# A change to a kernel

A Trainium2 kernel in raw Bass. Each change is traced through the code before it is run; then its result is given, and at the end why.

## The inputs

From the reference program:

~~~python
D_MODEL = 1024
BATCH = 1
SEQ = 4096
DEPTH = 1
CHUNK = 64
EPS = 1e-6
DN_HEADS = 4
DN_HEAD_DIM = 128
DN_WIDTH = DN_HEADS * DN_HEAD_DIM
CONV_K = 4
SW_HEADS = 8
SW_KV_HEADS = 2
SW_GROUP = SW_HEADS // SW_KV_HEADS
SW_HEAD_DIM = 64
SW_WIDTH = SW_HEADS * SW_HEAD_DIM
SW_KV_WIDTH = SW_KV_HEADS * SW_HEAD_DIM
WINDOW = 128
WINDOW_CHUNKS = WINDOW // CHUNK
ROPE_THETA = 10000.0
D_MIX = DN_WIDTH + SW_WIDTH
IN_SPLITS = (DN_WIDTH, DN_WIDTH, DN_WIDTH, DN_WIDTH, DN_HEADS, DN_HEADS,
             SW_WIDTH, SW_KV_WIDTH, SW_KV_WIDTH, SW_WIDTH)
IN_COLS = int(sum(IN_SPLITS))
IN_OFFSETS = [int(o) for o in np.cumsum(IN_SPLITS)[:-1]]
kernel_name = "hybrid_gated_deltanet_swa_sink_sandwich"
_drawn_inputs = setup_inputs
def setup_inputs(seed: int = 0) -> dict:
    key = jax.random.key(seed)
    ks = jax.random.split(key, 12)
    x = jax.random.normal(ks[0], (BATCH, SEQ, D_MODEL), jnp.float32)
    pre_norm_w = 1.0 + 0.05 * jax.random.normal(ks[1], (DEPTH, D_MODEL), jnp.float32)
    w_in = jax.random.normal(ks[2], (DEPTH, D_MODEL, IN_COLS), jnp.float32) * D_MODEL ** -0.5
    conv_w = jax.random.normal(ks[3], (DEPTH, CONV_K, 3 * DN_WIDTH), jnp.float32) * CONV_K ** -0.5
    a_init = jax.random.uniform(ks[4], (DEPTH, DN_HEADS), jnp.float32, 1.0, 16.0)
    dn_a_log = jnp.log(a_init)
    dt = jnp.exp(jax.random.uniform(ks[5], (DEPTH, DN_HEADS), jnp.float32,
                                    np.log(1e-3), np.log(1e-1)))
    dn_dt_bias = dt + jnp.log(-jnp.expm1(-dt))
    dn_out_norm_w = 1.0 + 0.05 * jax.random.normal(ks[6], (DEPTH, DN_HEAD_DIM), jnp.float32)
    sw_sinks = 0.5 * jax.random.normal(ks[7], (DEPTH, SW_HEADS), jnp.float32)
    w_out = jax.random.normal(ks[8], (DEPTH, D_MIX, D_MODEL), jnp.float32) * D_MIX ** -0.5
    post_norm_w = 1.0 + 0.05 * jax.random.normal(ks[9], (DEPTH, D_MODEL), jnp.float32)
    return {"x": x, "pre_norm_w": pre_norm_w, "w_in": w_in, "conv_w": conv_w,
            "dn_a_log": dn_a_log, "dn_dt_bias": dn_dt_bias, "dn_out_norm_w": dn_out_norm_w,
            "sw_sinks": sw_sinks, "w_out": w_out, "post_norm_w": post_norm_w}
def setup_inputs(seed=0):
    import zlib
    import numpy as np
    out = dict(_drawn_inputs(seed))
    spreads = {}
    factors = {'sw_sinks': 64.0}
    for name, (base, spread) in spreads.items():
        noise = np.random.default_rng([zlib.crc32(name.encode()), seed]).standard_normal(out[name].shape)
        drawn = base * np.exp(spread * noise) if base else spread * noise
        out[name] = __import__('jax').numpy.asarray(drawn.astype(out[name].dtype))
    for name, factor in factors.items():
        out[name] = (out[name] * factor).astype(out[name].dtype)
    return out
~~~

## The kernel

This version passes the check below. Parts that the changes do not touch are left out, as marked.

~~~python
from contextlib import ExitStack
import concourse.bass as bass
from concourse import mybir
ALU = mybir.AluOpType
ACT = mybir.ActivationFunctionType
AX_X = mybir.AxisListType.X
F32 = mybir.dt.float32
F16 = mybir.dt.float16
I32 = mybir.dt.int32
RMAX = bass.bass_isa.ReduceOp.max
TOK = 128
CHUNK = 64
EPS = 1e-6
DN_HEADS = 4
SW_HEADS = 8
DH_B = 64
LEVELS = 7
BASE = 4
BLOCK = 2 ** BASE
GATE_LINKS = 15
BASE_LINKS = 2 * (BLOCK - 1)
NEG = -1e30
MIX_TOP = 60000.0
X_SCALE = 2.0 ** 10
SERIES = [1.0 / (2 * n + 1) for n in range(8)]
COL_Q, COL_K, COL_V, COL_QB, COL_KVB, COL_ZA, COL_ZB = 0, 512, 1024, 1536, 2048, 2312, 2824
KV = 264
FILL_ZA, FILL_V, FILL_KVB, FILL_QB, FILL_K, FILL_ZB, FILL_Q = range(7)
FILL_COL = {FILL_ZA: COL_ZA, FILL_V: COL_V, FILL_ZB: COL_ZB, FILL_K: COL_K, FILL_Q: COL_Q}
PIECES = [(f, b) for f in range(7) for b in range({FILL_KVB: 2}.get(f, 4))]
GROUP = {FILL_Q: 0, FILL_K: 1, FILL_V: 2}
FIRST_BANK = {FILL_V: 6, FILL_KVB: 7, FILL_K: 4, FILL_QB: 1, FILL_ZA: 0, FILL_ZB: 5, FILL_Q: 3}
FIRST_ORDER = list(FIRST_BANK)
FIRST_USER = [FILL_QB, FILL_ZA]
EARLY = 8
W_SUMMED = 2176
OUT_ORDER = (4, 5, 6, 7, 0, 1, 2, 3)
LOW_PARTS = 4
class Nth:
    def __init__(self, sem, per, at):
        self.sem, self.per, self.at = sem, per, at
def done(eng, event, tile):
    if isinstance(tile, int) and tile < 0:
        return
    if isinstance(event, Nth):
        eng.wait_ge(event.sem, tile * event.per + (event.at + 1))
    else:
        eng.wait_ge(event, tile + 1)
def build(nc, x, pre_norm_w, w_in, conv_w, dn_a_log, dn_dt_bias, dn_out_norm_w, sw_sinks, w_out,
          post_norm_w, const32, const16, rotary, out):
    _, SEQ, D = x.shape
    COLS = w_in.shape[2]
    NT = SEQ // TOK
    NC = D // 128
    assert NT % 2 == 0 and COL_ZB + 512 == COLS and COL_KVB + KV == COL_ZA
    with ExitStack() as ctx:
        def sb(name, shape, dt=F32):
            return ctx.enter_context(nc.sbuf_tensor(name, shape, dt))
        def sem(name):
            return ctx.enter_context(nc.semaphore(name))
        def sems(name, n):
            return [sem(f"{name}{i}") for i in range(n)]
        bank = [ctx.enter_context(nc.psum_tensor(f"bank{i}", [128, 512], F32)) for i in range(8)]
        w_raw = sb("w_raw", [128, NC + 1, COLS])
        w_half = w_raw[:, :, :].bitcast(F16).rearrange("p c (s n) -> p c s n", s=2)
        spare = w_raw[:, NC, :]
        gate_a = [spare[:, 512 * i:512 * i + 512].rearrange("p (h n) -> p h n", h=4) for i in range(2)]
        gate_b = spare[:, 1024:1536].rearrange("p (h n) -> p h n", h=4)
        k_tail = spare[:, 1536:2048].rearrange("p (h n) -> p h n", h=4)
# ... lines 70 to 92 left out
        decay = sb("decay", [128, 4, 128])
        mt = sb("mt", [128, 4, 128])
        cw = sb("cw", [128, 4, 128])
        inv_t = sb("inv_t", [128, 4, 128])
# ... lines 97 to 111 left out
        y_out = sb("y_out", [128, D])
        m_block = x_in[:, 0:BLOCK * 4 * BLOCK].rearrange("p (j h n) -> p j h n", j=BLOCK, h=4)
        def w_out_half(c, m=1):
            slot = y_out[:, :] if m == 0 and c == OUT_ORDER[0] else w_o[:, (c - 1) % NC, :]
            return slot.bitcast(F16).rearrange("p (s n) -> p s n", s=2)
# ... lines 117 to 126 left out
        near_dram = nc.dram_tensor("near_scratch", (128, 4 * BLOCK), F32, kind="Internal").ap()
# ... lines 128 to 133 left out
        def xt_first(c):
            return (decay, mt)[c // 4][:, c % 4, :]
        def fill_bank(t, f):
            return bank[FIRST_BANK[f] if t == 0 else (t + f) % 2]
        def x_split(n):
            return x_half_1 if n == 1 else x_half
        def cut(at, n):
            return small[:, at:at + n]
# ... lines 142 to 153 left out
        row_max, sink_arg, row_sum = cut(146, 8), cut(154, 8), cut(162, 8)
        o_sq, o_arg, o_f = cut(170, 4), cut(174, 4), cut(178, 4)
        x_sq, x_arg, x_rs = cut(182, 1), cut(183, 1), cut(184, 1)
        y_sq, y_arg, y_rs = cut(185, 2), cut(187, 1), cut(188, 1)
# ... lines 158 to 165 left out
        const_loaded, x_loaded, rot_loaded, res_loaded, stored, wo_loaded, pw_loaded = (
            sem(n) for n in ("const_loaded", "x_loaded", "rot_loaded", "res_loaded",
                             "stored", "wo_loaded", "pw_loaded"))
# ... lines 169 to 172 left out
        wo_scale_ready, wo_hi_ready, wo_lo_ready, wo_ready, setup_turned, heads_loaded = (
            sem(n) for n in ("wo_scale_ready", "wo_hi_ready", "wo_lo_ready", "wo_ready", "setup_turned", "heads_loaded"))
# ... lines 175 to 208 left out
        qr_turned, kr_turned, q_t_ready, k_win_ready, v_win_ready, scores_ready = (
            sem(n) for n in ("qr_turned", "kr_turned", "q_t_ready", "k_win_ready", "v_win_ready",
                             "scores_ready"))
        soft_link, no_chunk, sub_ready, exp_ready, rsum_ready, soft_ready, soft_turned, soft_t_ready, pv_ready, \
            out_b_ready = (sem(n) for n in ("soft_link", "no_chunk", "sub_ready", "exp_ready", "rsum_ready", "soft_ready",
                                            "soft_turned", "soft_t_ready", "pv_ready", "out_b_ready"))
        ks_ready, rhs_ready, w_mm_ready, w_ready, qs_ready, qs_used, ds_ready, aw_ready, state_ready, o_ready = (
            sem(n) for n in ("ks_ready", "rhs_ready", "w_mm_ready", "w_ready", "qs_ready", "qs_used",
                             "ds_ready", "aw_ready", "state_ready", "o_ready"))
        o_sq_ready, o_link, o_arg_ready, o_f_ready, on_ready, o_turned, out_a_ready = (
            sem(n) for n in ("o_sq_ready", "o_link", "o_arg_ready", "o_f_ready", "on_ready", "o_turned",
                             "out_a_ready"))
        out_a_raw, out_a_high, out_b_raw, out_b_high = (
            sem(n) for n in ("out_a_raw", "out_a_high", "out_b_raw", "out_b_high"))
        y_ready, y_sq_ready, y_rs_ready, y_used, post_ready = (
            sem(n) for n in ("y_ready", "y_sq_ready", "y_rs_ready", "y_used", "post_ready"))
        def turned_x(eng, t):
            eng.wait_ge(xt_ready, NC + t)
        fill_used = {FILL_ZA: gate_a_ready, FILL_V: conv_in_ready[2], FILL_KVB: kv_raw_ready,
                     FILL_QB: q_raw_ready, FILL_ZB: gate_b_ready, FILL_K: conv_in_ready[1],
                     FILL_Q: conv_in_ready[0]}
        block = ctx.enter_context(nc.Block())
        def bc(ap, n):
            return ap.unsqueeze(2).broadcast_to([128, ap.shape[1], n])
        def over_heads(ap, h):
            return ap.unsqueeze(1).broadcast_to([128, h, ap.shape[1]])
        def over_heads2(ap):
            return ap.unsqueeze(1).broadcast_to([128, 4, ap.shape[1], ap.shape[2]])
        def halves(ap, lv, which):
            a = " h" if len(ap.shape) == 3 else ""
            ap = ap.rearrange(f"p{a} (b s m) -> p{a} b s m", s=2, m=2 ** lv)
            return ap[:, :, :, which, :] if a else ap[:, :, which, :]
        def mask_halves(ap, lv, which, h=4):
            a = halves(ap, lv, which)
            return a.unsqueeze(1).broadcast_to([128, h, a.shape[1], a.shape[2]])
        mask_t = bank[3][:, 0:64 * (LEVELS - 2)].bitcast(F16).rearrange("p (l n) -> p l n", n=128)
        def columns(flat_ap, lv):
            if lv == LEVELS - 2:
                return flat_ap.rearrange("p (q r) -> p q r", r=2 ** lv)
            return flat_ap.rearrange("p (q s r) -> p q s r", s=2, r=2 ** lv)
        def next_columns(lv, which, lo=0, hi=4):
            m = 2 ** lv
            if lv == LEVELS - 2:
                return t_top[:, lo:hi, m * which:m * which + m]
            v = t_buf[lv % 2].rearrange("p (s h n) -> p s h n", s=2, h=4)[:, :, lo:hi, :]
            return v.rearrange("p s h (q w r) -> p (h q) s w r", w=2, r=m)[:, :, :, which, :]
        def turned(lv):
            return bank[6 if lv < 4 else 4][:, 0:128]
        def t_even(lv):
            return t_buf[(lv - 1) % 2][:, 0:128]
        def t_odd(lv):
            return t_buf[(lv - 1) % 2][:, 128:256]
        def heads(b):
            return bank[b][:, :].rearrange("p (h n) -> p h n", h=4)
        def run_steps(eng, step):
            for t in range(NT + 1):
                step(t, t % 2, t > 0, t < NT, t < NT - 1)
        @block.sync
        def _(sp):
# ... lines 268 to 273 left out
            for c in range(NC):
                r = slice(128 * c, 128 * c + 128)
                for at, lo, hi in ((COL_Q, 0, 1536), (COL_ZA, 1536, 2048), (COL_QB, 2056, 2824),
                                   (COL_ZB, 2824, 3336), (COL_KVB + 256, 2048, 2056)):
                    sp.dma_start(w_raw[:, c + 1, at:at + hi - lo], w_in[0, r, lo:hi]).then_inc(w_loaded[c], 16)
            done(sp, xh_ready, 0)
# ... lines 280 to 282 left out
            def step(t, p, mix, proj, prep):
# ... lines 284 to 299 left out
                    sp.wait_ge(stored, m * 16)
                    sp.dma_start(y_out[:, :], x[0, bass.ds(m * TOK, TOK), :]).then_inc(res_loaded, 16)
                if not mix:
                    sp.wait_ge(w_hi_ready, 2 * NC)
                    sp.wait_ge(w_lo_ready, LOW_PARTS * NC)
                    done(sp, fill_ready[FILL_Q], 0)
                    sp.dma_start(post_w, post_norm_w.broadcast_to([128, D])).then_inc(pw_loaded, 16)
                if prep and mix:
                    done(sp, to_ready, m)
                    sp.dma_start(x_in[:, :], x[0, bass.ds((t + 1) * TOK, TOK), :]).then_inc(x_loaded, 16)
                if m == 0:
                    sp.wait_ge(wo_ready, 1)
                    sp.dma_start(y_out[:, :], x[0, 0:TOK, :]).then_inc(res_loaded, 16)
            run_steps(sp, step)
            done(sp, post_ready, NT - 1)
            sp.dma_start(out[0, bass.ds((NT - 1) * TOK, TOK), :], y_out[:, :]).then_inc(stored, 16)
            sp.wait_ge(stored, NT * 16)
        @block.tensor
        def _(pe):
            mm = nc.tensor.matmul
            pe.wait_ge(const_loaded, 5 * 16)
            nc.tensor.transpose(bank[2][:, 0:57], rows, ident[0:57, 0:57]).then_inc(setup_turned, 1)
            for lv in range(LEVELS - 2):
                last = nc.tensor.transpose(mask_t[:, lv, :], masks[:, lv, :], ident16)
            last.then_inc(setup_turned, 1)
            def turn_x(n):
                done(pe, xh_ready, n)
                done(pe, w_ready, n - 2)
                done(pe, o_ready, n - 2)
                for s in range(2):
                    if s:
                        done(pe, xl_ready, n - 1)
                    dst = bank[6 + s][:, :].bitcast(F16).rearrange("p (c n) -> p c n", c=NC)
                    for c in range(NC):
                        last = nc.tensor.transpose(dst[:, c, :], x_split(n)[:, s, 128 * c:128 * c + 128], ident16)
                last.then_inc(x_turned, 1)
            def first_fills():
                for c in range(NC):
                    pe.wait_ge(w_loaded[c], 80)
                    pe.wait_ge(xt_ready, c + 1)
                    for f in FIRST_ORDER[2:] + FIRST_ORDER[:2] if c == 0 else FIRST_ORDER:
                        if c == 0 and f in (FILL_V, FILL_KVB):
                            pe.wait_ge(xt_ready, 4 if f == FILL_V else NC)
                        if c == 0 and f == FILL_Q:
                            pe.wait_ge(mask_link, 1)
                        dst = bank[FIRST_BANK[f]]
                        if f in FILL_COL:
                            for b in range(4):
                                col = FILL_COL[f] + 128 * b
                                last = mm(dst[:, 128 * b:128 * b + 128], w_raw[:, c + 1, col:col + 128], xt_first(c),
                                          start=c + b == 0, stop=c == NC - 1 and b == 3)
                        else:
                            col, n_col = (COL_QB, 512) if f == FILL_QB else (COL_KVB, KV)
                            last = mm(dst[:, 0:n_col], xt_first(c), w_raw[:, c + 1, col:col + n_col],
                                      start=c == 0, stop=c == NC - 1)
                        if c == NC - 1:
                            last.then_inc(fill_ready[f], 1)
                    if c < NC - 1:
                        last.then_inc(w_used, 1)
                turn_tops(w_top[:, 0:2], 1)
                done(pe, conv_in_ready[2], 0)
                done(pe, kv_raw_ready, 0)
                turn_x(1)
            def turn_tops(tops, n):
                pe.wait_ge(tops_made, n)
                for i in range(tops.shape[1]):
                    last = nc.tensor.transpose(bank[2][:, 128 + 128 * i:256 + 128 * i],
                                               tops[:, i:i + 1].broadcast_to([128, 128]), ident)
                last.then_inc(tops_turned, 1)
            def step(t, p, mix, proj, prep):
# ... lines 370 to 372 left out
                def fill(n, ahead=False):
# ... lines 374 to 377 left out
                    while issued < (n if ahead else asked):
# ... lines 379 to 383 left out
                        if b == 0 and t == 1 and f < 2:
                            done(pe, fill_used[FIRST_USER[f]], 0)
                        elif b == 0:
                            done(pe, fill_used[(f - 2) % 7], t if f >= 2 else m)
                        if f in FILL_COL:
                            col = FILL_COL[f] + 128 * b
                            for c in range(NC):
                                for ws, xs in ((0, 0), (0, 1), (1, 0)):
                                    last = mm(dst[:, 128 * b:128 * b + 128], w_half[:, c, ws, col:col + 128],
                                              xt_half[:, xs, c, :], start=(c == 0 and ws + xs == 0),
                                              stop=(c == NC - 1 and ws == 1))
                        else:
                            col, n_col, per = (COL_QB, 512, NC // 4) if f == FILL_QB else (COL_KVB, KV, NC // 2)
                            for c in range(per * b, per * b + per):
                                for xs, ws in ((0, 0), (0, 1), (1, 0)):
                                    last = mm(dst[:, 0:n_col], xt_half[:, xs, c, :],
                                              w_half[:, c, ws, col:col + n_col], start=(c == 0 and ws + xs == 0),
                                              stop=(c == NC - 1 and xs == 1))
                        if (f, b + 1) not in PIECES:
                            last.then_inc(fill_ready[f], 1)
                def per_head(b, lhs, right, event=None, start=True, stop=True):
                    for h in range(4):
                        last = mm(bank[b][:, 128 * h:128 * h + 128], lhs[:, h, :],
                                  right[:, h, :] if len(right.shape) == 3 else right, start=start, stop=stop)
                    last.then_inc(event.sem if isinstance(event, Nth) else event, 1)
                def level_p(lv):
# ... lines 410 to 427 left out
                    for h in (0, 2, 1, 3):
                        at = 64 - 64 * (h // 2)
                        last = mm(bank[2][at:at + 64, 64 * (h % 2):64 * (h % 2) + 64], mt[0:64, h, 64:128],
                                  t_top[0:64, h, :], start=True, stop=True)
                    last.then_inc(p_turn[lv].sem, 1)
# ... lines 433 to 454 left out
                def gate_columns(t):
                    done(pe, g_ready, t)
                    done(pe, state_ready, t - 1)
                    mm(bank[2][:, 0:4], upper, g_tok, start=True, stop=True).then_inc(g_col_t, 1)
# ... lines 459 to 475 left out
                done(pe, w_ready, m - 1)
                done(pe, o_ready, m - 1)
                for h in range(4):
                    last = nc.tensor.transpose(heads(6)[:, h, :], k4[:, h, :], ident)
# ... lines 480 to 561 left out
                def project_out(chunks, src, begin, event=None):
                    for i, c in enumerate(chunks):
                        for xs, ws in ((0, 0), (0, 1), (1, 0)):
                            for n in range(2):
                                last = mm(bank[4 + n][:, :], src[:, xs, i, :],
                                          w_out_half(c, m)[:, ws, 512 * n:512 * n + 512],
                                          start=(begin and i == 0 and xs + ws == 0),
                                          stop=(not begin and i == len(chunks) - 1 and xs == 1))
                    if event is not None:
                        last.then_inc(event, 1)
# ... lines 572 to 578 left out
                for h in range(4):
                    last = nc.tensor.transpose(heads(3)[:, h, :], mt[:, h, :], ident)
                last.then_inc(o_turned, 1)
                if proj:
                    gate_columns(t)
# ... lines 584 to 597 left out
        def _(act):
# ... lines 599 to 602 left out
            def normalise(n):
                act.wait_ge(x_loaded, (n + 1) * 16)
                high = x_split(n)[:, 0, :]
                f(high, x_in[:, :], ACT.Square, accum_out=x_sq).then_inc(x_sq_ready, 1)
                done(act, x_rs_ready, n)
                f(x_first[:, :] if n == 0 else high, x_in[:, :], ACT.Identity, scale=x_rs).then_inc(xh_ready, 1)
            def copy_xt(n):
                done(act, x_turned, n)
                if n == 1:
                    act.wait_ge(w_range_ready, 1)
                else:
                    done(act, fill_ready[FILL_Q], n - 1)
                for s in range(2):
                    src = bank[6 + s][:, :].bitcast(F16).rearrange("p (c n) -> p c n", c=NC)
                    for c in range(NC):
                        last = f(xt_half[:, s, c, :], src[:, c, :], ACT.Identity, scale=x_factor[:, c:c + 1])
                last.then_inc(xt_ready, 1)
            def w_out_sums(part):
                act.wait_ge(wo_loaded, 16 * NC)
                for c in (2 * part, 2 * part + 1):
                    act.wait_ge(sums_ready, NC + c)
                    f(unread, w_o[:, c, :], ACT.Abs, accum_out=wo_sum[:, c:c + 1]).then_inc(sums_ready, 1)
            def w_out_high(i):
                if i:
                    act.wait_ge(wo_lo_ready, i)
                else:
                    act.wait_ge(wo_scale_ready, 1)
                    done(act, x_turned, 1)
                c = OUT_ORDER[i]
                f(w_out_half(c, 0)[:, 0, :], w_o[:, c, :], ACT.Identity, scale=wo_scale[:, c // 4:c // 4 + 1]).then_inc(
                    wo_hi_ready, 1)
            def conv_fill(t, p, fl):
                g = GROUP[fl]
                prev = {2: 0, 1: 2, 0: 1}[g]
                done(act, fill_ready[fl], t)
                done(act, conv_ready[prev], t - 1 if g == 2 else t)
                done(act, conv_in_ready[g], t - 1)
                if t == 1 and g == 2:
                    act.wait_ge(w_range_ready, 2)
                f(conv_in[:, :, 0:3], halo[:, 4 * g:4 * g + 4, :], ACT.Copy)
                new = fill_bank(t, fl)[:, :].rearrange("p (h n) -> p h n", h=4)
                f(conv_in[:, :, 3:3 + TOK], new, ACT.Copy).then_inc(halo_used, 1)
                done(act, Nth(halo_used, 3, {2: 0, 1: 1, 0: 2}[g]), t)
                f(halo[:, 4 * g:4 * g + 4, :], new[:, :, TOK - 3:TOK], ACT.Copy).then_inc(conv_in_ready[g], 1)
            def conv_tanh(t, g):
                prev = {2: 0, 1: 2, 0: 1}[g]
                done(act, conv_ready[g], t)
                done(act, qkv_ready[prev], t - 1 if g == 2 else t)
                f(tanh_c[:, :], qkv[:, 4 * g:4 * g + 4, :].rearrange("p h n -> p (h n)"), ACT.Tanh,
                  scale=0.5).then_inc(tanh_c_ready[g], 1)
            def tanh_gate(t, p, fl):
                done(act, fill_ready[fl], t)
                if fl == FILL_ZA:
                    done(act, gate_b_ready, t - 1)
                else:
                    done(act, gate_a_ready, t)
                f(tanh_z[:, :], fill_bank(t, fl)[:, :], ACT.Tanh, scale=0.5 if t == 0 else half_unscale).then_inc(
                    tanh_za_ready if fl == FILL_ZA else tanh_zb_ready, 1)
            def small_fill(t, p):
                done(act, fill_ready[FILL_KVB], t)
                done(act, k_rot_ready, t - 1)
                done(act, g_ready, t - 1)
                b = fill_bank(t, FILL_KVB)
                units = 1.0 if t == 0 else unscale
                f(ab, b[:, 256:264], ACT.Identity, scale=units).then_inc(ab_ready, 1)
                f(k_raw[:, :, :].rearrange("p h n -> p (h n)"), b[:, 0:128], ACT.Identity, scale=units)
                done(act, pv_ready, t - 2)
                f(v_tok[p][:, :], b[:, 128:256], ACT.Identity, scale=units).then_inc(kv_raw_ready, 1)
                act.wait_ge(ab_ready, t + 1)
                f(beta_tanh, ab[:, 0:4], ACT.Tanh, scale=0.5)
            def query_raw(t):
                done(act, fill_ready[FILL_QB], t)
                done(act, pv_ready, t - 1)
                if t == 0:
                    done(act, x_turned, 0)
                f(shared[:, 0:512], fill_bank(t, FILL_QB)[:, :], ACT.Identity, scale=1.0 if t == 0 else unscale).then_inc(
                    q_raw_ready, 1)
            def first_step():
                query_raw(0)
                tanh_gate(0, 0, FILL_ZA)
                copy_xt(1)
                w_out_sums(0)
                done(act, soft_arg_ready, 0)
                f(soft_exp, soft_arg, ACT.Exp).then_inc(soft_exp_ready, 1)
                conv_tanh(0, 2)
                conv_fill(0, 0, FILL_K)
                tanh_gate(0, 0, FILL_ZB)
                w_out_sums(1)
                conv_tanh(0, 1)
                conv_fill(0, 0, FILL_Q)
                w_out_sums(2)
                conv_tanh(0, 0)
                w_out_sums(3)
            def step(t, p, mix, proj, prep):
# ... lines 697 to 701 left out
                def copy_u(lv):
                    done(act, t_turned[lv], m)
                    if lv == LEVELS - 1:
                        both = bank[3][:, 0:256].rearrange("p (g n) -> p g n", g=2)
                        for r in (1, 0):
                            for hh in range(2):
                                last = f(inv_u[64 * r:64 * r + 64, hh:4:2, 64 * r:64 * r + 64],
                                         both[64 * hh:64 * hh + 64, :, 64 * r:64 * r + 64], ACT.Copy)
                        last.then_inc(u_ready[lv].sem, 1)
                        return
                    f(u_odd, turned(lv), ACT.Copy).then_inc(u_ready[lv].sem, 1)
                    f(next_columns(lv, 1), columns(t_odd(lv), lv), ACT.Copy).then_inc(t_moved[lv].sem, 1)
# ... lines 714 to 741 left out
                if proj:
                    tanh_gate(t, p, FILL_ZA)
                    if first:
                        w_out_high(2)
                    conv_fill(t, p, FILL_V)
                    if first:
                        w_out_high(3)
# ... lines 749 to 775 left out
                if proj:
                    conv_tanh(t, 2)
                    conv_fill(t, p, FILL_K)
                if mix:
                    copy_u(6)
                    done(act, out_b_raw, m)
                    f(out_b_half[:, 0, :, :], heads(6), ACT.Copy).then_inc(out_b_high, 1)
                if first:
                    w_out_high(4)
# ... lines 785 to 789 left out
                if proj:
                    tanh_gate(t, p, FILL_ZB)
                if mix:
                    done(act, o_ready, m)
                    for h in range(4):
                        last = f(prod[:, h, :], mt[:, h, :], ACT.Square, accum_out=o_sq[:, h:h + 1])
                    last.then_inc(o_sq_ready, 1)
                if first:
                    w_out_high(6)
                if proj:
                    conv_tanh(t, 1)
                if first:
                    w_out_high(7)
                if mix:
                    done(act, out_a_raw, m)
                    f(out_a_half[:, 0, :, :], heads(3), ACT.Copy).then_inc(out_a_high, 1)
                if proj:
                    conv_fill(t, p, FILL_Q)
                    if prep:
                        copy_xt(t + 1)
                    conv_tanh(t, 0)
                if mix:
                    done(act, y_ready, m)
                    for n in range(2):
                        last = f(unread[:, 512 * n:512 * n + 512], bank[4 + n][:, :], ACT.Square,
                                 accum_out=y_sq[:, n:n + 1])
                    last.then_inc(y_sq_ready, 1)
            def w_high(c):
                act.wait_ge(w_scale_ready, c + 1)
                if c:
                    act.wait_ge(w_used, c)
                    act.wait_ge(w_lo_ready, LOW_PARTS * (c - 1) + 2)
                for part in range(2):
                    r = slice(COLS // 2 * part, COLS // 2 * part + COLS // 2)
                    f(w_half[:, c, 0, r], w_raw[:, c + 1, r], ACT.Identity, scale=row_scale[:, c:c + 1]).then_inc(
                        w_hi_ready, 1)
# ... lines 826 to 834 left out
            normalise(1)
            conv_fill(0, 0, FILL_V)
            small_fill(0, 0)
            w_high(NC - 1)
# ... lines 839 to 842 left out
        def _(dve):
            v = nc.vector
            def set_masks():
                for lv in range(1, LEVELS - 1):
                    dve.wait_ge(mask_link, lv)
                    v.tensor_tensor(masks[:, lv, :], ident16 if lv == 1 else masks[:, lv - 1, :], mask_sym[:, lv - 1, :],
                                    ALU.add).then_inc(mask_link, 1)
                dve.wait_ge(mask_link, LEVELS - 1)
                for lv in range(BASE, LEVELS - 1):
                    v.tensor_tensor(fold[lv], masks[:, lv, 0:64], masks[:, lv, 64:128], ALU.add)
                v.tensor_reduce(spot, ident.rearrange("p (b n) -> p n b", n=BLOCK), AX_X, ALU.add).then_inc(mask_link, 1)
                v.memset(inv_u[64:128, :, 0:64], 0.0)
                v.memset(state[:, :, :], 0.0)
                v.memset(v_win[:, :], 0.0)
            def low_half(n):
                done(dve, xh_ready, n)
                v.scalar_tensor_tensor(x_split(n)[:, 1, :], x_in[:, :], x_rs, x_split(n)[:, 0, :], ALU.mult,
                                       ALU.subtract).then_inc(xl_ready, 1)
            def w_out_low(i):
                dve.wait_ge(wo_hi_ready, i + 1)
                if i:
                    dve.wait_ge(wo_lo_ready, i)
                c = OUT_ORDER[i]
                dst = w_out_half(c, 0)
                v.scalar_tensor_tensor(dst[:, 1, :], w_o[:, c, :], wo_scale[:, c // 4:c // 4 + 1], dst[:, 0, :],
                                       ALU.mult, ALU.subtract).then_inc(wo_lo_ready, 1)
                if i == NC - 1:
                    dve.wait_ge(wo_lo_ready, NC)
                    v.tensor_copy(w_out_half(OUT_ORDER[0]), w_out_half(OUT_ORDER[0], 0)).then_inc(wo_ready, 1)
            def convolve(t, fl, taps=range(4), after=None, tile=0, between=iter(()), blocks=range(4)):
                g = GROUP[fl]
                for i in taps:
                    if i == 0:
                        done(dve, conv_in_ready[g], t)
                        if after is not None:
                            done(dve, after, tile)
                        if t == 1 and fl == FILL_V:
                            dve.wait_ge(setup_link, taps_scaled)
                    if i:
# ... lines 882 to 892 left out
            def silu(t, g):
                done(dve, tanh_c_ready[g], t)
                y = qkv[:, 4 * g:4 * g + 4, :].rearrange("p h n -> p (h n)")
                v.scalar_tensor_tensor(y, tanh_c[:, :], 1.0, y, ALU.add, ALU.mult).then_inc(qkv_ready[g], 1)
            def gate(t, p, fl):
                done(dve, tanh_za_ready if fl == FILL_ZA else tanh_zb_ready, t)
                dst = gate_a[p] if fl == FILL_ZA else gate_b
                if t == 0:
                    done(dve, fill_ready[FILL_Q], 0)
                v.scalar_tensor_tensor(dst, tanh_z[:, :].rearrange("p (h n) -> p h n", h=4), 1.0,
                                       fill_bank(t, fl)[:, :].rearrange("p (h n) -> p h n", h=4), ALU.add, ALU.mult).then_inc(
                    gate_a_ready if fl == FILL_ZA else gate_b_ready, 1)
            def gates(t):
                count = 0
                def link(ins):
                    nonlocal count
                    count += 1
                    ins.then_inc(gate_link, 1)
                def linked():
                    dve.wait_ge(gate_link, t * GATE_LINKS + count)
# ... lines 913 to 952 left out
                def link(ins):
                    nonlocal count
                    count += 1
                    ins.then_inc(base_made, 1)
                def linked():
                    dve.wait_ge(base_made, m * (BASE_LINKS + 2) + count)
# ... lines 959 to 977 left out
            def step(t, p, mix, proj, prep):
                m = t - 1
                first = isinstance(m, int) and m == 0
                def couple(lv):
                    done(dve, p_turn[lv], m)
                    if lv == LEVELS - 1:
                        v.tensor_copy(below_top[64:128, 0:128], bank[2][64:128, 0:128])
                        v.tensor_copy(below_top[64:128, 128:256], bank[2][0:64, 0:128]).then_inc(p_ready[lv].sem, 1)
                        return
                    for r in range(2):
                        last = v.tensor_tensor(below[:, 64 * r:64 * r + 64], bank[2 + r][:, 0:64],
                                               fold[lv], ALU.mult)
                    last.then_inc(p_ready[lv].sem, 1)
                def update(lv):
                    done(dve, tp_turn[lv], m)
                    for pair in range(2):
                        last = v.tensor_tensor(next_columns(lv, 0, 2 * pair, 2 * pair + 2),
                                               columns(t_even(lv)[:, 64 * pair:64 * pair + 64], lv),
                                               columns(bank[2 + pair][:, 256:320], lv), ALU.subtract)
                    last.then_inc(t_ready[lv].sem, 1)
# ... lines 998 to 1016 left out
                if mix:
# ... lines 1018 to 1050 left out
                    done(dve, m_ready, m)
                    v.tensor_tensor(prod, mt[:, :, :], over_heads(same_base, 4), ALU.mult).then_inc(near_made, 1)
                    done(dve, near_masked, m)
                    v.tensor_reduce(m_near, prod.rearrange("p h (b n) -> p h n b", n=BLOCK), AX_X, ALU.add).then_inc(
# ... lines 1055 to 1061 left out
                    done(dve, exp_cols_ready, m)
                    v.tensor_tensor(k_tail, heads(6), bc(exp_cols[:, 4:8], 128), ALU.mult).then_inc(k_tail_ready, 1)
                    if first:
                        w_out_low(1)
# ... lines 1066 to 1069 left out
                if mix:
                    done(dve, v_turned, m)
                    done(dve, key_norm_ready, m)
                    done(dve, w_mm_ready, m - 1)
                    v.tensor_tensor(rhs[:, :, :], heads(7), bc(key_norm, 128), ALU.mult).then_inc(vn_ready, 1)
                if mix:
                    done(dve, scores_ready, m)
# ... lines 1077 to 1092 left out
                if proj:
                    convolve(t, FILL_V, [0], v_turned if mix else None, m)
                if mix:
                    inversion = invert_base(m)
# ... lines 1097 to 1108 left out
                if proj:
                    convolve(t, FILL_V, [1])
                    next(gate_steps)
                if mix:
# ... lines 1113 to 1118 left out
                if proj:
                    convolve(t, FILL_V, [2])
                if mix:
                    done(dve, pv_ready, m)
                    done(dve, y_ready, m - 1)
                    v.tensor_tensor(heads(6), heads(6), gate_b, ALU.mult).then_inc(out_b_raw, 1)
                    update(4)
                if proj:
                    convolve(t, FILL_V, [3], between=gate_steps, blocks=range(2))
                if mix:
                    couple(5)
                if proj:
                    convolve(t, FILL_V, [3], between=gate_steps, blocks=range(2, 4))
                if mix:
                    update(5)
# ... lines 1134 to 1137 left out
                if proj:
                    convolve(t, FILL_K, [0], ks_ready if mix else None, m, gate_steps)
                if mix:
                    done(dve, out_b_high, m)
                    v.tensor_tensor(out_b_half[:, 1, :, :], heads(6), out_b_half[:, 0, :, :],
                                    ALU.subtract).then_inc(out_b_ready, 1)
# ... lines 1144 to 1151 left out
                if proj:
                    convolve(t, FILL_K, [1], between=gate_steps)
                if mix:
                    done(dve, w_mm_ready, m)
                    v.tensor_tensor(cw[:, :, :], heads(6), bc(key_nc, 128), ALU.mult).then_inc(w_ready, 1)
                    done(dve, qs_ready, m)
                    v.tensor_tensor(mt[:, :, :], heads(3), bc(exp_cols[:, 0:4], 128), ALU.mult).then_inc(qs_used, 1)
                if proj:
                    convolve(t, FILL_K, [2], between=gate_steps)
                    for _ in gate_steps:
                        pass
                if first:
                    w_out_low(4)
                if mix:
                    done(dve, aw_ready, m)
                    done(dve, qs_used, m)
                    v.tensor_tensor(mt[:, :, :], mt[:, :, :], heads(7), ALU.add).then_inc(o_ready, 1)
                    for h in range(4):
                        last = v.scalar_tensor_tensor(state[:, h, :], state[:, h, :], exp_cols[:, 8 + h:9 + h],
# ... lines 1171 to 1176 left out
                    v.scalar_tensor_tensor(o_arg, norms[:, 4:8], EPS * 4 * 128, o_arg, ALU.mult, ALU.add).then_inc(
                        o_arg_ready, 1)
                if proj:
                    convolve(t, FILL_K, [3])
                if first:
                    w_out_low(5)
                if prep:
                    low_half(t + 1)
                if proj:
                    gate(t, p, FILL_ZB)
                if first:
                    w_out_low(6)
                if mix:
                    done(dve, o_turned, m)
                    v.tensor_tensor(heads(3), heads(3), gate_a[1 - p], ALU.mult).then_inc(out_a_raw, 1)
                if proj:
                    silu(t, 1)
                if first:
                    w_out_low(7)
                if mix:
                    done(dve, out_a_high, m)
                    v.tensor_tensor(out_a_half[:, 1, :, :], heads(3), out_a_half[:, 0, :, :],
                                    ALU.subtract).then_inc(out_a_ready, 1)
                if proj:
                    done(dve, g_col_t, t)
                    done(dve, exp_cols_ready, m)
                    v.tensor_copy(g_cols[:, 0:4], bank[2][:, 0:4]).then_inc(g_cols_used, 1)
                    convolve(t, FILL_Q, range(4), qs_ready if mix else None, m)
                    silu(t, 0)
            def finish(m):
                done(dve, y_rs_ready, m)
                for n in range(2):
                    last = v.scalar_tensor_tensor(shared[:, 512 * n:512 * n + 512], bank[4 + n][:, :], y_rs,
                                                  post_w[:, 512 * n:512 * n + 512], ALU.mult, ALU.mult)
                last.then_inc(y_used, 1)
            links = 0
            def link(ins):
                nonlocal links
                links += 1
                ins.then_inc(setup_link, 1)
            def linked():
                dve.wait_ge(setup_link, links)
# ... lines 1219 to 1229 left out
            def w_low(c, part):
                if c < 0:
                    return
                dve.wait_ge(w_hi_ready, 2 * c + part // 2 + 1)
                if c and part == 0:
                    dve.wait_ge(w_lo_ready, LOW_PARTS * c)
                n = COLS // LOW_PARTS
                r = slice(n * part, n * part + n)
                v.scalar_tensor_tensor(w_half[:, c, 1, r], w_raw[:, c + 1, r], row_scale[:, c:c + 1],
                                       w_half[:, c, 0, r], ALU.mult, ALU.subtract).then_inc(w_lo_ready, 1)
# ... lines 1240 to 1326 left out
        def _(pool):
# ... lines 1328 to 1332 left out
            g.memset(power[:, 8:16], 0.5).then_inc(pool_set, 1)
            pool.wait_ge(pool_set, 1)
            def rotate(dst, src, swap, n):
                cos, sin = rot_tab[:, 0:64], rot_tab[:, 64:128]
                g.tensor_tensor(dst, src, over_heads(cos, n), ALU.mult)
                for h in range(2):
                    last = g.tensor_tensor(swap[:, :, 32 * h:32 * h + 32], src[:, :, 32 - 32 * h:64 - 32 * h],
                                           over_heads(sin[:, 32 * h:32 * h + 32], n), ALU.mult)
                return last
            def step(t, p, mix, proj, prep):
                m = t - 1
                def pack_m(lv):
                    ones = one.broadcast_to([128, 128]).rearrange("p (h b r) -> p h b r", h=4, r=2 ** lv)
                    for r in range(2):
                        odd = mt[:, :, 64 * r:64 * r + 64].rearrange("p h (b s r) -> p h b s r", s=2, r=2 ** lv)
                        last = g.tensor_tensor(m_odd[lv % 2][:, 128 * r:128 * r + 128].rearrange(
                            "p (h b r) -> p h b r", h=4, r=2 ** lv), odd[:, :, :, 1, :], ones, ALU.mult)
                    last.then_inc(m_odd_ready[lv].sem, 1)
                if mix:
                    done(pool, k_norms_ready, m)
                    g.tensor_tensor(key_norm, norms[:, 0:4], power[:, 8:12], ALU.pow).then_inc(key_norm_ready, 1)
                    done(pool, near_masked, m)
                    done(pool, to_ready, m - 1)
                    g.tensor_tensor(base_inv[:, :, :], over_heads(spot, 4),
                                    one.broadcast_to([128, 4 * BLOCK]).rearrange("p (h n) -> p h n", h=4),
                                    ALU.mult).then_inc(base_set, 1)
                    if not (isinstance(m, int) and m == 0):
                        post(m - 1)
                    done(pool, aw_ready, m - 1)
                    pack_m(4)
                    pack_m(5)
                if proj:
                    pool.wait_ge(rot_loaded, (t + 1) * 16)
                    done(pool, kv_raw_ready, t)
                    if mix:
                        done(pool, kr_turned, m)
                    rotate(k_rot[:, :, 0, :], k_raw[:, :, :], k_sw[:, :, :], 2).then_inc(rot_link, 1)
                    pool.wait_ge(rot_link, t * 2 + 1)
                    g.tensor_tensor(k_rot[:, :, 1, :], k_rot[:, :, 0, :], k_sw[:, :, :], ALU.add)
                    g.tensor_tensor(k_rot[:, :, 0, :], k_rot[:, :, 0, :], k_sw[:, :, :], ALU.add).then_inc(k_rot_ready, 1)
                if proj:
                    done(pool, q_raw_ready, t)
                    if mix:
                        done(pool, scores_ready, m)
                    q8 = q_rot[:, :].rearrange("p (h n) -> p h n", h=8)
                    rotate(q8, rot_in, rot_sw, 8).then_inc(rot_link, 1)
                    pool.wait_ge(rot_link, t * 2 + 2)
                    g.tensor_tensor(q8, q8, rot_sw, ALU.add).then_inc(q_rot_ready, 1)
                if prep and mix:
                    root_x(t + 1)
                if mix:
                    done(pool, o_arg_ready, m)
                    g.tensor_tensor(o_f, o_arg, power[:, 0:4], ALU.pow).then_inc(o_f_ready, 1)
                    done(pool, o_f_ready, m)
                    g.tensor_tensor(o_f, o_f, (out_f_first if m == 0 else out_f).broadcast_to([128, 4]), ALU.mult).then_inc(pool_link, 1)
                    pool.wait_ge(pool_link, m * 3 + 1)
                    g.tensor_tensor(mt[:, :, :], mt[:, :, :], bc(o_f, 128), ALU.mult).then_inc(on_ready, 1)
                    done(pool, y_sq_ready, m)
                    g.tensor_tensor(y_arg, y_sq[:, 0:1], y_sq[:, 1:2], ALU.add).then_inc(pool_link, 1)
                    pool.wait_ge(pool_link, m * 3 + 2)
                    g.tensor_tensor(y_arg, y_arg, eps_y, ALU.add).then_inc(pool_link, 1)
                    pool.wait_ge(pool_link, m * 3 + 3)
                    g.tensor_tensor(y_rs, y_arg, power[:, 0:1], ALU.pow).then_inc(y_rs_ready, 1)
            def post(m):
                done(pool, y_used, m)
                pool.wait_ge(res_loaded, (m + 1) * 16)
                g.tensor_tensor(y_out[:, :], y_out[:, :], shared[:, :], ALU.add).then_inc(post_ready, 1)
            def root_x(n):
                done(pool, x_sq_ready, n)
                g.tensor_tensor(x_arg, x_sq, eps_sum, ALU.add).then_inc(x_link, 1)
                done(pool, Nth(x_link, 2, 0), n)
                g.tensor_tensor(x_arg, x_arg, power[:, 0:1], ALU.pow).then_inc(x_link, 1)
                done(pool, Nth(x_link, 2, 1), n)
                g.tensor_tensor(x_rs, x_arg, root_scale, ALU.mult).then_inc(x_rs_ready, 1)
            root_x(0)
            root_x(1)
            pool.wait_ge(mask_link, LEVELS)
            run_steps(pool, step)
            post(NT - 1)
_INS = ["x", "pre_norm_w", "w_in", "conv_w", "dn_a_log", "dn_dt_bias", "dn_out_norm_w", "sw_sinks", "w_out",
        "post_norm_w"]
def _constants(seq):
# ... lines 1415 to 1421 left out
    masks = []
    row, col = at[:, None], at[None, :]
    for lv in range(LEVELS - 1):
        m = 2 ** lv
        masks.append((col // (2 * m) == row // (2 * m)) & (col // m % 2 == 0) & (row // m % 2 == 1))
    const16 = np.ascontiguousarray(np.stack([masks[0].T] + masks[1:] + [np.eye(n, dtype=bool)], 1).astype(np.float16))
    half = DH_B // 2
# ... lines 1429 to 1432 left out
def kernel(**inputs):
# ... lines 1434 to 1440 left out
    for name, a in data.items():
        arrays[f"in_{name}_dram"] = a
        args.append(nc.dram_tensor(f"in_{name}_dram", a.shape, mybir.dt.from_np(a.dtype), kind="ExternalInput").ap())
    args.append(nc.dram_tensor("out_0_dram", data["x"].shape, F32, kind="ExternalOutput").ap())
# ... lines 1445 to 1448 left out
~~~

## The check

Each version is built for the chip and then run in the instruction-level simulator with its race detector on. The run must end, and the outputs must be finite and agree with the reference within bounds. A version can fail by a data race, a semaphore race, a deadlock, NaN or inf, wrong values, a read of memory that it has not written, or a refusal by the build. The simulator fills memory that was never written with NaN and refuses most reads of bytes that still belong to an earlier tile. The race detector takes semaphore waits and drains, with what follows from them, as order. Queue order serves between TensorE's matmuls and transposes, except in the row-tile case below; on another engine it does not order a compute instruction's write after an earlier compute instruction's read, whatever the distance. It also counts as data races, when nothing orders them, two engines on one PSUM bank and 32-partition quadrant, reads included; two matmuls from different row tiles of one tiling mode into one bank and quadrant; and two Pool instructions in which different Q7 cores both read or both write the same 16 partitions, the cores being counted from each operand's start partition. A wait on an engine's compute instruction covers its earlier compute instructions. Most reads of SBUF or PSUM bytes last written under another tensor's name are refused, padding included.

## Change 1, to the kernel above

~~~diff
--- before.py
+++ after.py
@@ -26,7 +26,8 @@
 COL_Q, COL_K, COL_V, COL_QB, COL_KVB, COL_ZA, COL_ZB = 0, 512, 1024, 1536, 2048, 2312, 2824
 KV = 264
 FILL_ZA, FILL_V, FILL_KVB, FILL_QB, FILL_K, FILL_ZB, FILL_Q = range(7)
-FILL_COL = {FILL_ZA: COL_ZA, FILL_V: COL_V, FILL_ZB: COL_ZB, FILL_K: COL_K, FILL_Q: COL_Q}
+FILL_ROWS = {FILL_ZA: (COL_ZA, 512), FILL_QB: (COL_QB, 512), FILL_KVB: (COL_KVB, KV)}
+FILL_COL = {FILL_V: COL_V, FILL_ZB: COL_ZB, FILL_K: COL_K, FILL_Q: COL_Q}
 PIECES = [(f, b) for f in range(7) for b in range({FILL_KVB: 2}.get(f, 4))]
 GROUP = {FILL_Q: 0, FILL_K: 1, FILL_V: 2}
 FIRST_BANK = {FILL_V: 6, FILL_KVB: 7, FILL_K: 4, FILL_QB: 1, FILL_ZA: 0, FILL_ZB: 5, FILL_Q: 3}
@@ -218,8 +219,8 @@
         o_sq_ready, o_link, o_arg_ready, o_f_ready, on_ready, o_turned, out_a_ready = (
             sem(n) for n in ("o_sq_ready", "o_link", "o_arg_ready", "o_f_ready", "on_ready", "o_turned",
                              "out_a_ready"))
-        out_a_raw, out_a_high, out_b_raw, out_b_high = (
-            sem(n) for n in ("out_a_raw", "out_a_high", "out_b_raw", "out_b_high"))
+        out_a_high, out_b_raw, out_b_high, o_gated = (
+            sem(n) for n in ("out_a_high", "out_b_raw", "out_b_high", "o_gated"))
         y_ready, y_sq_ready, y_rs_ready, y_used, post_ready = (
             sem(n) for n in ("y_ready", "y_sq_ready", "y_rs_ready", "y_used", "post_ready"))
         def turned_x(eng, t):
@@ -309,6 +310,7 @@
                     sp.dma_start(x_in[:, :], x[0, bass.ds((t + 1) * TOK, TOK), :]).then_inc(x_loaded, 16)
                 if m == 0:
                     sp.wait_ge(wo_ready, 1)
+                    done(sp, y_ready, 0)
                     sp.dma_start(y_out[:, :], x[0, 0:TOK, :]).then_inc(res_loaded, 16)
             run_steps(sp, step)
             done(sp, post_ready, NT - 1)
@@ -349,7 +351,7 @@
                                 last = mm(dst[:, 128 * b:128 * b + 128], w_raw[:, c + 1, col:col + 128], xt_first(c),
                                           start=c + b == 0, stop=c == NC - 1 and b == 3)
                         else:
-                            col, n_col = (COL_QB, 512) if f == FILL_QB else (COL_KVB, KV)
+                            col, n_col = FILL_ROWS[f]
                             last = mm(dst[:, 0:n_col], xt_first(c), w_raw[:, c + 1, col:col + n_col],
                                       start=c == 0, stop=c == NC - 1)
                         if c == NC - 1:
@@ -393,7 +395,7 @@
                                               xt_half[:, xs, c, :], start=(c == 0 and ws + xs == 0),
                                               stop=(c == NC - 1 and ws == 1))
                         else:
-                            col, n_col, per = (COL_QB, 512, NC // 4) if f == FILL_QB else (COL_KVB, KV, NC // 2)
+                            (col, n_col), per = FILL_ROWS[f], NC // (2 if f == FILL_KVB else 4)
                             for c in range(per * b, per * b + per):
                                 for xs, ws in ((0, 0), (0, 1), (1, 0)):
                                     last = mm(dst[:, 0:n_col], xt_half[:, xs, c, :],
@@ -801,7 +803,7 @@
                 if first:
                     w_out_high(7)
                 if mix:
-                    done(act, out_a_raw, m)
+                    done(act, o_turned, m)
                     f(out_a_half[:, 0, :, :], heads(3), ACT.Copy).then_inc(out_a_high, 1)
                 if proj:
                     conv_fill(t, p, FILL_Q)
@@ -1186,9 +1188,6 @@
                     gate(t, p, FILL_ZB)
                 if first:
                     w_out_low(6)
-                if mix:
-                    done(dve, o_turned, m)
-                    v.tensor_tensor(heads(3), heads(3), gate_a[1 - p], ALU.mult).then_inc(out_a_raw, 1)
                 if proj:
                     silu(t, 1)
                 if first:
@@ -1381,12 +1380,15 @@
                 if prep and mix:
                     root_x(t + 1)
                 if mix:
+                    done(pool, o_ready, m)
+                    g.tensor_tensor(rhs[:, :, :], mt[:, :, :], gate_a[1 - p], ALU.mult).then_inc(o_gated, 1)
                     done(pool, o_arg_ready, m)
                     g.tensor_tensor(o_f, o_arg, power[:, 0:4], ALU.pow).then_inc(o_f_ready, 1)
                     done(pool, o_f_ready, m)
                     g.tensor_tensor(o_f, o_f, (out_f_first if m == 0 else out_f).broadcast_to([128, 4]), ALU.mult).then_inc(pool_link, 1)
                     pool.wait_ge(pool_link, m * 3 + 1)
-                    g.tensor_tensor(mt[:, :, :], mt[:, :, :], bc(o_f, 128), ALU.mult).then_inc(on_ready, 1)
+                    done(pool, o_gated, m)
+                    g.tensor_tensor(mt[:, :, :], rhs[:, :, :], bc(o_f, 128), ALU.mult).then_inc(on_ready, 1)
                     done(pool, y_sq_ready, m)
                     g.tensor_tensor(y_arg, y_sq[:, 0:1], y_sq[:, 1:2], ALU.add).then_inc(pool_link, 1)
                     pool.wait_ge(pool_link, m * 3 + 2)
~~~

### Trace

1. The hunks, in order.
   - Constants: a new `FILL_ROWS` holds ZA, QB and KVB, and ZA leaves `FILL_COL`.
   - Semaphores: `out_a_raw` goes and `o_gated` comes, so the count is unchanged.
   - SP: `done(sp, y_ready, 0)` is added before the tile 0 load into `y_out`.
   - PE first fill: `col, n_col = FILL_ROWS[f]`. PE later fills: the same, with `per`.
   - ACT: the copy of `heads(3)` into `out_a_half` waits `o_turned`, not `out_a_raw`.
   - DVE: the wait on `o_turned` and the in-place gating of bank 3 are removed.
   - Pool: a product of `mt` and `gate_a[1 - p]` goes into `rhs`; the scaling by `o_f` then reads `rhs` and writes `mt`.

2. ZA layout. Before, ZA used `w_raw` or `w_half` as the stationary operand, giving features by tokens per head. Now `xt` is stationary and the weights move: a matmul is lhsT.T @ rhs, so bank rows are tokens and the 512 columns are (head, feature). `tanh_gate` and `gate` are elementwise over 512 columns and work in either layout. `mt` before its transpose has to be tokens by (head, feature): `o_arg`, from a sum along the free axis per head, gives `o_f` as [128,4], which is broadcast by `bc(o_f, 128)` along the free axis, so partitions are tokens. The gate now multiplies before the transpose, and layouts match.

3. Fill arithmetic, NC = 8. For ZA `per` = 8 // 4 = 2: pieces b = 0..3 cover chunks 0-1, 2-3, 4-5, 6-7. For KVB `per` = 4 with two pieces. QB stays at 2. `PIECES` still gives ZA four entries. `start` holds only at c = 0 with both splits 0, and `stop` at c = 7 with xs = 1, the final split. Each chunk does (0,0), (0,1), (1,0). A 512-column fp32 output fills exactly one bank, the limit the Trainium skill states on its PSUM page. In the first fill, `start=c == 0` covers the whole bank in one matmul. ZA at t = 0 has bank 0 alone.

4. Scale. Does the token layout break `half_unscale`? The same column is already used for feature-major ZB, and `unscale` for token-major QB, so one factor serves both layouts unless its cut, left out, varies by partition; since row scales act on the contracted dimension, they cannot depend on the output partition. `o_f` still carries `out_f_first` for m = 0 and `out_f` otherwise. The product o × gate × o_f is the old one in another order; the intermediate stays fp32. No per-feature factor appeared in the removed DVE line, so none is lost.

5. `gate_a` read by Pool. At step t, `gate_a[1 - p]` is the buffer of tile m. For t = 1: p = 1, index 0, written by `gate(0, 0, FILL_ZA)`; for t = 2, index 1. The last trip, t = NT (even), reads index 1, written at t = NT-1. Pool waits `o_ready` m, an increment by a DVE instruction issued after that gate in the DVE queue; a wait covers its earlier ones. The overwrite: `gate(t+1, ...)` writes the same index at the next step. Is Pool's read finished? DVE still does `done(dve, out_a_high, m)` in step t; ACT raises it after `o_turned` m, PE's transposes of `mt`. Their wait for `on_ready` is in lines left out, but the transposes read the `mt` that instruction writes, and the diff leaves that wait alone. Pool issues `on_ready` after waiting `o_gated`. The chain closes.

6. `rhs` reuse. DVE writes it at `vn_ready`, and PE reads it for `w_mm_ready`. DVE waits `w_mm_ready` m before `cw`, then raises `o_ready`, so Pool's write comes after PE's read and every earlier DVE use. Later matmuls use `cw` and `k_tail` as far as the printed names show. The next write, in step t+1 after `w_mm_ready` m-1 and `key_norm_ready`, must follow Pool's read of `rhs`: DVE's `out_a_high` wait of step t covers it through `on_ready`. In addition, `key_norm_ready` of the new tile is a later Pool instruction.

7. `mt` on Pool. The product reads `mt` after `o_ready`. The rewrite must follow ACT's squares: `o_arg_ready` derives from `o_sq_ready` through the sum of squares. Pool's own read is closed by `done(pool, o_gated, m)`, which also orders the `rhs` write before its read. All operands are SBUF, starting at partition 0, so each Q7 core keeps its own 16 partitions; there is no PSUM operand, which GpSimd could not touch. `o_gated` counts one per tile, so the threshold m+1 is right for m = 0, 1 and NT-1.

8. Bank 3. PE transposes, then ACT reads on `o_turned`, then DVE subtracts after `out_a_high`. The readers are serial. PE's next write to the bank comes after DVE's `out_a_ready`, which the projection needs. ACT's write of `out_a_half` against last tile's projection reads: `o_turned` is a PE increment issued after that projection, so it covers them.

9. What went with DVE's `o_turned` wait? Between its old place and `out_a_high` stand `silu(t, 1)` and `w_out_low(7)`. `silu` waits `tanh_c_ready` and rewrites a block that `convolve` had already taken over after `ks_ready`. `w_out_low(7)` writes slot 2, then copies `y_out` to slot 3. The tile 0 projection of chunks 4..7 reads `y_out`, 4, 5 and 6, so neither write meets a PE read. ACT's reads of slots 2 and 3 are covered by the `wo_hi_ready` waits, 7 and 8.

10. The lost edge that matters: `wo_ready` no longer follows `o_turned`, so the SP load into `y_out` could overtake PE's reads of chunk 4 there. `done(sp, y_ready, 0)` closes this, since `y_ready` follows the whole projection. Could SP block a cycle? At t = 1 the x load for tile 2 is issued before this wait. `y_ready` 0 needs PE, ACT, DVE and Pool work of step 1; ACT reaches its own wait on `y_ready` in step 1 after `copy_xt(2)`, which needs only that x load. Pool's `post(0)`, which needs `res_loaded`, sits in step 2. SP transfers of step 1 in lines 284 to 299 come earlier in its queue. No cycle shows.

11. Pool order. Pool now waits `o_ready` before `o_arg_ready`; the latter follows `o_ready` anyway, so no new dependency arises. ACT's `w_out_high(7)` needs `wo_lo_ready` 7, issued by DVE before the `silu`, unaffected.

12. Weighing. No fault was found. The riskiest new access is the reuse of `rhs` and the early `y_out` load; the first is closed by `w_mm_ready` before `o_ready` and by `out_a_high`, the second by `done(sp, y_ready, 0)`. The remaining doubt is a use of `rhs` or `out_a_raw` in lines left out. The forecast is a pass.

Verdict before the run: it passes the check (chance of passing: 88 in 100).

### Result

The version passed the check. It also gave the right result on a Trainium2 chip.

## Why change 1 passed

A near version failed with a data race:

~~~text
RaceCondition: Single-core race (core 0)
WRITE(y_out) without proper synchronization with prior op READ(y_out) which is PE instruction #709, but this WRITE is only synchronized with PE instructions through #656. The current op is SDMA packets on HWDGE queue of SP (qSPDynamicHW) engines 0,1,2,3,4,5,6,7,8,9,10,11,12,13,14,15 (#61 on engine 0).
Prior Instruction I-1343 :  PE Matmult out=[dt.float32@bank4_set:[[512, 128], [1, 512]]] in=[dt.float16@y_out_set:[[2048, 128], [1, 512]], dt.float16@out_b_half_set+512:[[1024, 128], [1, 128]]] start_tensor_calc=False stop_tensor_calc=False tile_size=(128, 128) tile_position=(0, 0) 
[cut]
~~~

From that version to this one:

~~~diff
--- before.py
+++ after.py
@@ -311,4 +311,5 @@
                 if m == 0:
                     sp.wait_ge(wo_ready, 1)
+                    done(sp, y_ready, 0)
                     sp.dma_start(y_out[:, :], x[0, 0:TOK, :]).then_inc(res_loaded, 16)
             run_steps(sp, step)
~~~

The place most easily broken is `y_out`. For tile 0, `w_out_half` puts chunk 4's weights there: `m == 0 and c == OUT_ORDER[0]`. PE reads them in `project_out`, and SP later loads `x[0, 0:TOK, :]` over them.

In the kernel before the change SP waited only `wo_ready` directly before this load. DVE raises that in `w_out_low(7)`, which stood after `done(dve, o_turned, m)`. Since PE's `o_turned` increment likely follows the chunk 4 matmuls (the calls are left out), `wo_ready` carried their order. Change 1 removes that wait along with the DVE gating of bank 3. `wo_ready` then covers only earlier PE work.

The near version, without the added line, shows this. The load's WRITE(y_out) raced with PE #709, a matmul reading `y_out` and `out_b_half` into bank 4, while the load was ordered only through #656. `done(sp, y_ready, 0)` is the sole difference between the versions. The rule comes from the message: a write needs synchronization with the earlier read.

The other new reuse, `rhs`, holds because DVE waits `w_mm_ready` before raising `o_ready`, on which Pool waits. DVE's next `rhs` write waits `key_norm_ready`, raised by a later Pool instruction. PE's uses of `rhs` are left out.

The trace in hindsight. The forecast was right. Step 10 decided it: it named the lost edge from `o_turned` through `wo_ready` and the line that replaces it, and the near run confirms that edge.

One false step, 10: `copy_xt(2)` "needs only that x load". The code waits `done(act, x_turned, n)` and `done(act, fill_ready[FILL_Q], n - 1)`, so it also needs PE's turning of tile 2 and the Q fill of tile 1. The absence of a cycle still stands by the run.

Parts of steps 4 to 8 and 10 rested on left-out lines: the cut of `half_unscale`, PE's wait for `on_ready`, PE's uses of `rhs`, the chain from `o_sq_ready` to `o_arg_ready`, PE's wait for `out_a_ready`, and the `y_ready` increment. The passing run settles the doubt in step 12 about hidden uses of `rhs` or `out_a_raw` for the check; the chip run gave the right result too.

To carry over. When a change removes an instruction together with its wait, list what later increments on that engine carried through that wait, here `wo_ready` to a DMA that overwrites weights PE still reads. Check that each lost order that is still needed is given back by waits or drains, with what follows from them, here by a wait on `y_ready`, which follows the reads.
